# A change to a kernel

A Trainium2 kernel in Tile. Each change is traced through the code before it is run; then its result is given, and at the end why.

## The inputs

From the reference program:

~~~python
D_MODEL = 1024
BATCH = 1
SEQ = 256
DEPTH = 1
CTX_LEN = 256
GRID_W = 64
A_HEADS = 4
A_DK = 128
A_DV = 128
A_KW = A_HEADS * A_DK
A_VW = A_HEADS * A_DV
A_CHUNK = 64
B_WIDTH = 512
HYENA_ORDER = 2
HYENA_SHORT = 3
HYENA_EMB = 33
HYENA_BANDS = (HYENA_EMB - 1) // 2
HYENA_FFN = 64
HYENA_FAST_DECAY = 0.3
HYENA_SLOW_DECAY = 1.5
HYENA_TARGET = 1e-2
HYENA_SHIFT = 0.05
HYENA_L1_EPS = 1e-6
D_FF = 2816
N_MOD = 9
RMS_EPS = 1e-6
COL_V = 0
COL_FFW = COL_V + A_VW
COL_FBW = COL_FFW + A_KW
COL_Q = COL_FBW + A_KW
COL_G = COL_Q + A_KW
COL_HY = COL_G + A_VW
COL_MERGE = COL_HY + 3 * B_WIDTH
IN_COLS = COL_MERGE + 2 * D_MODEL
DEPTH_2 = 2
CHUNK = 64
SSD_HEAD_DIM = 64
SSD_WIDTH = D_MODEL // 2
SSD_HEADS = SSD_WIDTH // SSD_HEAD_DIM
SSD_GROUPS = 2
SSD_HPG = SSD_HEADS // SSD_GROUPS
SSD_STATE = 64
SSD_CONV = 4
SSD_XBC = SSD_WIDTH + 2 * SSD_GROUPS * SSD_STATE
RWKV_HEAD_DIM = 64
RWKV_WIDTH = D_MODEL // 4
RWKV_HEADS = RWKV_WIDTH // RWKV_HEAD_DIM
RWKV_DECAY_RANK = 32
def setup_inputs(seed=0):
    out = dict(first_inputs(seed))
    for name, value in second_inputs(seed + 1).items():
        if name != "x":
            out[name + "_2"] = value
    return out
def setup_inputs(seed=0):
    import zlib
    import numpy as np
    out = dict(_drawn_inputs(seed))
    spreads = {}
    factors = {'ctx': 5.38,
     'c_ctx': 4.169,
     'hgrn_lb_logits': 8.0,
     'hyena_conv_b': 4.546,
     'hyena_freq1': 3.112,
     'hyena_freq2': 4.166,
     'ssd_conv_b_2': 4.879,
     'ssd_norm_g_2': 4.275,
     'rwkv_w2_2': 3.471,
     'rwkv_a0_2': 5.182,
     'rwkv_ln_g_2': 8.0,
     'rwkv_ln_b_2': 6.212,
     'gla_b_a_2': 4.635,
     'gla_norm_g_2': 8.0,
     'moe_b_rg_2': 8.0,
     'moe_b_re_2': 5.254}
    for name, (base, spread) in spreads.items():
        noise = np.random.default_rng([zlib.crc32(name.encode()), seed]).standard_normal(out[name].shape)
        drawn = base * np.exp(spread * noise) if base else spread * noise
        out[name] = jnp.asarray(drawn.astype(out[name].dtype))
    for name, factor in factors.items():
        out[name] = (out[name] * factor).astype(out[name].dtype)
    return out
~~~

## The kernel

This version passes the check below. Parts that the changes do not touch are left out, as marked.

~~~python
import math
from contextlib import ExitStack
import numpy as np
import concourse.bass as bass
import concourse.tile as tile
from concourse import mybir
import concourse._compat as _compat
def _warn_once_fixed(msg, *args, **kwargs):
    pass
_compat.warn_once_per_call_stack = _warn_once_fixed
_compat.log.warn_once_per_call_stack = _warn_once_fixed
F32 = mybir.dt.float32
F32R = mybir.dt.float32r
I32 = mybir.dt.int32
U8 = mybir.dt.uint8
AF = mybir.ActivationFunctionType
OP = mybir.AluOpType
# ... lines 18 to 20 left out
T = 256
# ... lines 22 to 34 left out
def _pos_embed():
    q = D // 4
    om = (1.0 / (np.float32(10000.0) ** (np.arange(q, dtype=np.float32) / np.float32(q)))).astype(np.float32)
    rows = T // 64
# ... lines 39 to 45 left out
def _consts():
# ... lines 47 to 51 left out
    rows = [(2 * n + u, 1.0) for u in range(2)] + [(511 - 2 * n - u, -1.0) for u in range(2)]
# ... lines 53 to 57 left out
    tt = (np.arange(T, dtype=fp) / fp(T - 1)).astype(fp)
# ... lines 59 to 78 left out
    rows = np.arange(12)[None] * 128 + p[:, None]
# ... lines 80 to 84 left out
def _layout(inp):
# ... lines 86 to 90 left out
    vecs, off = [], 0
# ... lines 92 to 178 left out
def body(tc, I, out, dump=None, stop=99):
    nc = tc.nc
    V, S, G, PE, SP = _engines(nc)
    dump = dump or (lambda name, ap: None)
    def pool(es, name, bufs=1, space=None, side=None):
        kw = dict(space=space) if space is not None else {}
        if side:
            kw["side"] = side
        return es.enter_context(tc.tile_pool(name=name, bufs=bufs, reuse_waits="tile", **kw))
    es = ExitStack()
    with es:
# ... lines 190 to 194 left out
        split = pool(one, "split", 4)
        small = pool(one, "small", 2)
        ps = pool(one, "ps", 1, PSUM)
        ones = const.tile([128, 256], F32, name="ones")
        V.memset(ones, 1.0)
        vec = const.tile([128, I["vec"].shape[1]], F32, name="vec")
        ident = const.tile([128, 128], F32, name="ident")
# ... lines 202 to 210 left out
        eps6, eps5, eps12, eps64 = (eps[:, i:i + 1] for i in range(4))
        def vcol(name, i=0):
            o, n = VEC[name]
            return vec[:, o + i:o + i + 1]
# ... lines 215 to 251 left out
        def mod_round(r):
            pm = ps.tile([128, 512], F32, name="pm", bufs=1)
# ... lines 254 to 269 left out
            pt = ps.tile([128, 4, 4, 2], F32, name="misc", bufs=1)
# ... lines 271 to 294 left out
        def rms_scale(x):
# ... lines 296 to 301 left out
            rs = small.tile([128, 256], F32, name="rs", bufs=2)
# ... lines 303 to 319 left out
        def half_ffn(work, hx, idx, mi, between=None):
            n = 256 * len(hx)
            mg = small.tile([128, 8, 2], F32, name="mg")
            for g in range(NG):
# ... lines 324 to 330 left out
                hh = work.tile([128, 2, 512], F32R, name="hh")
                hl = work.tile([128, 2, 512], F32R, name="hl")
                for f in range(2):
                    pg = ps.tile([128, 512], F32, name="pg", bufs=2)
# ... lines 335 to 344 left out
                    p = ps.tile([128, 512], F32, name="pd", bufs=2)
# ... lines 346 to 376 left out
            p = ps.tile([128, 512], F32, name="pd", bufs=2)[:64, :256]
            PE.matmul(p, w1, zt, start=True, stop=True)
            sin_of(h1, p, hv(0), hv(1), (a, n))
            p = ps.tile([128, 512], F32, name="pd", bufs=2)[:64, :256]
# ... lines 381 to 388 left out
                    p = ps.tile([128, 512], F32, name="pg", bufs=2)
# ... lines 390 to 396 left out
                pn = ps.tile([128, 512], F32, name="pd", bufs=2)
# ... lines 398 to 415 left out
        with ExitStack() as e1:
# ... lines 417 to 419 left out
            with ExitStack() as e2:
# ... lines 421 to 429 left out
                rs = [rms_scale(x) for x in (hT, hc)]
# ... lines 431 to 445 left out
        with ExitStack() as e1:
# ... lines 447 to 488 left out
                    p = ps.tile([128, 512], F32, name="pg", bufs=2)
# ... lines 490 to 494 left out
            for c in range(2, 6):
                w = w_in(c)
                dr, hs_ = divmod(c - 2, 2)
                hh = slice(2 * hs_, 2 * hs_ + 2)
# ... lines 499 to 521 left out
                pt = ps.tile([128, 4, 128], F32, name="misc", bufs=1)
# ... lines 523 to 535 left out
            st = hgp.tile([128, 2, 4, 256], F32, name="st")
            ks = hgp.tile([128, 4, 256], F32, name="qk", bufs=4)
            V.tensor_add(ks, kx[:, 0], kx[:, 1])
            for tt in range(2):
                p = ps.tile([128, 4, 128], F32, name="pu", bufs=2)
                tk = slice(128 * tt, 128 * tt + 128)
# ... lines 542 to 544 left out
            for lv in range(8):
# ... lines 546 to 559 left out
                for tt in range(2):
                    p = ps.tile([128, 4, 128], F32, name="pu", bufs=2)
                    tk = slice(128 * tt, 128 * tt + 128)
# ... lines 563 to 577 left out
                p = ps.tile([128, 256], F32, name="pd", bufs=2)
# ... lines 579 to 603 left out
            for h in range(2):
                hh = slice(2 * h, 2 * h + 2)
# ... lines 606 to 638 left out
                    pe, po = (ps.tile([128, 512], F32, name="pd", bufs=2) for _ in range(2))
# ... lines 640 to 681 left out
                    p = ps.tile([128, 256], F32, name="pg", bufs=2)
# ... lines 683 to 687 left out
            hpool = pool(es, "hpool", side="right")
            hk = hpool.tile([128, 2, 1024], F32, name="hk")
# ... lines 690 to 700 left out
            yh, yl = ahi[:, :, 256:], alo[:, :, 256:]
# ... lines 702 to 717 left out
                    p = ps.tile([128, 256], F32, name="pd", bufs=2)
# ... lines 719 to 730 left out
        with ExitStack() as e1:
# ... lines 732 to 738 left out
            cen, rs, r2, nrm = (hp.tile([128, 256], F32, name=n) for n in ("cen", "rs2", "r2", "nrm"))
            p = sum_d(sq_w, 256)
            pc = sum_d(None, 256, lambda k: hT[:, k], "pu")
            S.activation(cen, pc[:, :256], AF.Copy)
            S.activation(rs, p[:, :256], AF.Ln, bias=eps6)
            S.activation(r2, rs, AF.Exp, scale=-1.0)
            S.activation(rs, rs, AF.Exp, scale=-0.5)
# ... lines 746 to 750 left out
            S.activation(nrm, nrm, AF.Ln, bias=eps5)
            S.activation(nrm, nrm, AF.Exp, scale=-0.5)
            V.tensor_mul(nrm, nrm, rs)
        act.close()
        one.close()
        if stop <= 3:
            tail.close()
            return
        ringa = pool(es, "ringa", 3)
        lnp = pool(es, "lnp")
        pb = pool(es, "psb", 1, PSUM)
        big = lambda: pb.tile([128, 1024], F32, name="big", bufs=2)
        bank = lambda n="pg": pb.tile([128, 512], F32, name=n, bufs=2)
        cf = const.tile([128, 536], F32, name="cf")
        SP.dma_start(cf, I["cf"])
        strict, incl, blk = cf[:, :128], cf[:, 128:256], cf[:, 256:384]
        smask = cf[:, :256].rearrange("p (u t) -> p u t", u=2)
        iota, w8 = cf[:, 384:448], cf[:, 448:456]
        rowc, lim, prs = cf[:, 456:468], cf[:, 468:516], cf[:, 516:532]
        hmask = cf[:, 532:536]
        CW = -math.exp(-0.5)
        V.tensor_sub(lvl[:, 1], lvl[:, 1], lvl[:, 0])
        cm = lnp.tile([128, 2, 6, 64], U8, name="cm")
        idc = lnp.tile([128, 64], F32, name="idc")
        for b in range(2):
# ... lines 776 to 807 stand in the diff
            mx = pool(mxs, "mx")
            vc = lambda n, i=0: vcol(f"{n}{l}", i)
            fl = lambda x: x.rearrange("p a t -> p (a t)")
            yh = mx.tile([128, 8, 256], F32R, name="yh")
            yl = mx.tile([128, 8, 256], F32R, name="yl")
            misc = mx.tile([128, 256], F32, name="miscp")
            sde = ExitStack()
            ax = pool(sde, "ax")
            ah = ax.tile([128, 8, 256], F32R, name="ah")
            al = ax.tile([128, 8, 256], F32R, name="al")
            if l == 0:
                x, nrm = hT
                for k in range(8):
                    V.scalar_tensor_tensor(x[:, k], x[:, k], vcol("ln_in_g", k), nrm, op0=OP.mult, op1=OP.mult)
                    S.activation(ah[:, k], x[:, k], AF.Identity, bias=vcol("ln_in_b", k))
                    V.scalar_tensor_tensor(al[:, k], x[:, k], vcol("ln_in_b", k), ah[:, k].bitcast(F32),
                                           op0=OP.add, op1=OP.subtract)
                    G.tensor_scalar(x[:, k], x[:, k], vcol("ln_in_b", k), None, op0=OP.add)
                dump("hn", x)
                for tt in range(2):
                    for kq in range(2):
                        p = bank("pd")
                        for k in range(4):
                            PE.transpose(p[:, 128 * k:128 * k + 128], x[:, 4 * kq + k, 128 * tt:128 * tt + 128], ident)
                        S.activation(hk[:, tt, 512 * kq:512 * kq + 512], p, AF.Copy)
                rwfree()
            else:
                for kq in range(4):
                    p = bank("pd").rearrange("p (k t) -> p k t", k=2)
                    for k in range(2):
                        for tt in range(2):
                            PE.transpose(p[:, k, 128 * tt:128 * tt + 128],
                                         hk[:, tt, 128 * (2 * kq + k):128 * (2 * kq + k) + 128], ident)
# ... lines 841 to 846 left out
            def wsp(t):
                r = []
                for h in range(2):
# ... lines 850 to 853 left out
                    for e, x in ((V, slice(0, 640)), (G, slice(640, 1024))):
                        e.tensor_tensor(lo[:, x], c[:, x], hi[:, x].bitcast(F32), op=OP.subtract)
                    r.append((hi, lo))
                return lambda o, n=128: tuple(x[:, o % 1024:o % 1024 + n] for x in r[o // 1024])
            def slot(c):
                t = ringa.tile([128, 2048], F32, name="wa")
                SP.dma_start(t, I["w_in2"][l, c])
                with ExitStack() as es_:
                    for i in last if c < 2 else ():
                        es_.enter_context(tc.issue_after(i.ins))
                    return wsp(t)
            def proj(w, j):
                p = bank("pg")[:, :256]
# ... lines 867 to 869 left out
            def y_split(t, c):
                S.activation(yh[:, c], t, AF.Copy)
                V.tensor_sub(yl[:, c], t, yh[:, c].bitcast(F32))
            sd = pool(sde, "sd")
            gl = pool(sde, "gl")
            rwe = ExitStack()
            rw = pool(rwe, "rw", side="right")
# ... lines 877 to 879 left out
            wr = lnp.tile([128, 8, 36], F32, name="wr")
            S.dma_start(wr, I["w_r"][l])
            rb = lnp.tile([128, 36], F32, name="rb")
            wrg = lnp.tile([128, 8, 36], F32, name="wrg")
            def router_weights():
                p = bank("pd")
                o = VEC[f"sm{l}"][0] + 2
                PE.matmul(p[:, :36], vec[:36, o:o + 1].to_broadcast([36, 128]), ident[:36, :36], start=True, stop=False)
                for k in range(8):
# ... lines 889 to 894 stand in the diff
            gg_, er, kk, rwv = (rw.tile([128, 2, 256], F32, name=n) for n in ("gg_", "er", "kk", "rwv"))
            wag, wag2 = wg_[:, 0], wg_[:, 1]
            S.dma_start(wag2, I["wag2"][l])
            wa2 = gl.tile([16, 128], F32, name="wa2")
            S.dma_start(wa2, I["wa2"][l])
            rwp = {}
            def shift(p, i, o):
                S.activation(o, p, AF.Identity, scale=omu[:, i:i + 1])
                V.scalar_tensor_tensor(o[:, 1:], p[:, :255], vc("mu", i), o[:, 1:], op0=OP.mult, op1=OP.add)
# ... lines 904 to 906 left out
            def g_rw():
# ... lines 908 to 910 left out
                S.activation(misc, proj(w, 1), AF.Copy)
# ... lines 912 to 914 left out
                for n, i in (("k", 0), ("r", 1), ("v", 2)):
# ... lines 916 to 920 left out
                    if i == 0:
                        for a, b, o in ((0, 32, sg), (32, 64, ai), (64, 128, gg_)):
                            p = bank("pd").rearrange("p (j t) -> p j t", j=2)
                            for j in range(2):
                                PE.matmul(p[:, j], wag2[a:b, 128 * j:128 * j + 128], wag[a:b], start=True, stop=True)
                                if o is sg:
                                    S.activation(sg[:, j], p[:, j], AF.Sigmoid, bias=vc("w0", j))
                                elif o is ai:
                                    S.activation(ai[:, j], p[:, j], AF.Sigmoid, bias=vc("a0", j))
# ... lines 930 to 1040 left out
                for tt in range(2):
                    gs = kk[:, tt]
# ... lines 1043 to 1104 left out
            rows = sd.tile([128, 256], F32, name="rows")
            rt = sd.tile([128, 2, 128], F32, name="rt")
# ... lines 1107 to 1140 left out
            def g_sd():
# ... lines 1142 to 1175 left out
                for c in range(2):
                    py = bank("pg").rearrange("p (c t) -> p c t", c=2)
                    for hp_ in range(2 * c, 2 * c + 2):
# ... lines 1179 to 1189 left out
                        for h in range(2):
# ... lines 1191 to 1194 left out
                            xs = slice(64 * hd, 64 * hd + 64)
# ... lines 1196 to 1221 left out
            def g_gate():
                lg = gl.tile([128, 256], F32, name="kg")
# ... lines 1224 to 1241 left out
            def g_gl():
# ... lines 1243 to 1256 left out
                for tt in range(2):
                    p = bank("pg")[:, :256]
                    tk = slice(128 * tt, 128 * tt + 128)
# ... lines 1260 to 1270 left out
                for lv in range(-1, 8):
# ... lines 1272 to 1287 left out
                    if lv < 7:
# ... lines 1289 to 1292 left out
                        mk = lvl[:, 0, lv].unsqueeze(1).rearrange("p a (n u h) -> p a u n h", u=2, h=h)[:, :, 1]
                        for tt in range(2):
                            V.copy_predicated(up(sa)[:, :, 64 // h * tt:64 // h * (tt + 1)],
                                              mk.to_broadcast([128, 4, 64 // h, h]),
# ... lines 1297 to 1302 left out
                og = qx[:, 0:2]
                p = bank("pd").rearrange("p (j t) -> p j t", j=2)
                for hd in range(4):
                    j, h = divmod(hd, 2)
                    hs = slice(64 * h, 64 * h + 64)
                    c = slice(64 * hd, 64 * hd + 64)
# ... lines 1309 to 1311 left out
                S.activation(og, p, AF.Copy)
                sq = q8[:, 0:2]
                S.activation(sq, og, AF.Square)
                p = bank("pd")
                PE.matmul(p, blk, fl(sq), start=True, stop=True)
                S.activation(fl(sq), p, AF.Ln, scale=1.0 / 64, bias=eps6)
                S.activation(sq, sq, AF.Exp, scale=-0.5)
                V.tensor_mul(gg, gg, sq)
                for j in range(2):
                    V.scalar_tensor_tensor(og[:, j], og[:, j], vc("gnorm", j), gg[:, j], op0=OP.mult, op1=OP.mult)
                y_split(og, slice(6, 8))
                dump(f"yg{l}", og)
                yield
            gens = {"r": g_rw(), "s": g_sd(), "g": g_gl(), "d": g_dt(), "a": g_gate()}
# ... lines 1326 to 1350 stand in the diff
                    w = wsp(t)
                    p = [bank(("pg", "pd")[s % 2])[:, :256] for tt in range(2)]
                    for h, tt in ((0, 0), (0, 1), (1, 0), (1, 1)) if s < 3 else ((0, 0), (1, 0), (0, 1), (1, 1)):
                        tk = slice(128 * tt, 128 * tt + 128)
                        for k in range(4 * h, 4 * h + 4):
                            mm3(p[tt], (yh[:, k, tk], yl[:, k, tk]), w(256 * k, 256), k == 0, k == 7)
# ... lines 1357 to 1400 stand in the diff
            e4 = lambda x: x.rearrange("p a (g e) -> p a g e", g=4)
            o8 = lambda x: x.unsqueeze(3).to_broadcast([128, 2, 4, 8])
            ge, ee = lg[:, :, 32:], e4(lg[:, :, :32])
            def first_max(x, shape, w, name):
                mxv, km = (rt.tile(shape[:-1], F32, name=name + n) for n in "ml")
                key, oh = (rt.tile(shape, F32, name=name + n) for n in "ko")
                wide = lambda t: t.unsqueeze(len(shape) - 1).to_broadcast(shape)
                V.tensor_reduce(mxv, x, axis=AX.X, op=OP.max)
                V.tensor_tensor(key, x, wide(mxv), op=OP.is_equal)
                V.tensor_tensor(key, key, w, op=OP.mult)
                V.tensor_reduce(km, key, axis=AX.X, op=OP.max)
                V.tensor_tensor(oh, key, wide(km), op=OP.is_equal)
                return mxv, oh
            w48 = w8.unsqueeze(1).unsqueeze(1).to_broadcast([128, 2, 4, 8])
            m1, oh1 = first_max(ee, [128, 2, 4, 8], w48, "e1")
            gm, ohg = first_max(ge, [128, 2, 4], w8[:, 4:].unsqueeze(1).to_broadcast([128, 2, 4]), "g")
            e2 = t48("e2")
            V.scalar_tensor_tensor(e2, oh1, -1e30, ee, op0=OP.mult, op1=OP.add)
            m2, oh2 = first_max(e2, [128, 2, 4, 8], w48, "e2")
            sm = rt.tile([128, 2, 32], F32, name="sm_")
            o12 = t48("o12")
            V.tensor_add(o12, oh1, oh2)
            V.tensor_tensor(e4(sm), o12, o8(ohg), op=OP.mult)
            p = bank("pd")
            PE.matmul(p[:, :32], strict, sm[:, 0], start=True, stop=True)
            PE.matmul(p[:, 32:64], ones[:, :128], sm[:, 0], start=True, stop=False)
            PE.matmul(p[:, 32:64], strict, sm[:, 1], start=False, stop=True)
            pm = mp.tile([128, 2, 32], F32, name="pm")
            V.scalar_tensor_tensor(pm, p[:, :64].rearrange("p (a e) -> p a e", a=2), 1.0, sm, op0=OP.add, op1=OP.mult)
            gt = mp.tile([128, 2, 32], F32, name="gt")
            key = mp.tile([128, 48], F32, name="key")
            novf = mp.tile([128, 1], I32, name="novf")
            def gates():
                gx_, d4 = t4("gx"), t4("d4")
                gw, dd, g1, g2 = sc("gw"), sc("dd"), sc("g1"), sc("g2")
                V.tensor_tensor(gx_, ge, gm.unsqueeze(2).to_broadcast([128, 2, 4]), op=OP.subtract)
                S.activation(gx_, gx_, AF.Exp)
                V.tensor_sub(d4, m2, m1)
                V.tensor_mul(d4, d4, ohg)
                V.tensor_reduce(dd, d4, axis=AX.X, op=OP.add)
                S.activation(dd, dd, AF.Exp)
# ... lines 1442 to 1446 left out
                for o, w in ((oh1, g1), (oh2, g2)):
                    V.tensor_tensor(o, o, w.unsqueeze(3).to_broadcast([128, 2, 4, 8]), op=OP.mult)
                V.tensor_add(o12, oh1, oh2)
                V.tensor_tensor(e4(gt), o12, o8(ohg), op=OP.mult)
                p2 = bank("pd")
                for tt in range(2):
                    PE.matmul(p2[:, :32], ones[:, :128], sm[:, tt], start=tt == 0, stop=tt == 1)
                c16 = rt.tile([128, 16, 1], F32, name="c16")
                V.tensor_reduce(c16, p2[:, :32].rearrange("p (a e) -> p a e", e=2), axis=AX.X, op=OP.max)
                fl48 = rt.tile([128, 48], F32, name="fl48")
                V.tensor_tensor(fl48.rearrange("p (r a) -> p r a", r=3),
                                c16.rearrange("p a o -> p o a").to_broadcast([128, 3, 16]),
                                lim.rearrange("p (r a) -> p r a", r=3), op=OP.is_gt)
# ... lines 1460 to 1574 stand in the diff
                                        m16.to_broadcast([128, 2, 16]), op=OP.mult)
                        V.tensor_reduce(dst[:, tt], tp, axis=AX.X, op=OP.add)
                V.tensor_scalar(pp.rearrange("p a e o -> p (a e o)"), pp.rearrange("p a e o -> p (a e o)"), off[:, 0],
                                None, op0=OP.subtract)
# ... lines 1579 to 1585 stand in the diff
                    t = slot_tile(rings, f"d{c % 9}")
                    G.indirect_dma_start(out=t, out_offset=None, in_=moe_rows,
# ... lines 1588 to 1601 stand in the diff
            dump(f"mix{l}", hk)
            if stop <= 4 + 2 * l:
                m[0].close()
                return
            last = moe(l, *m)
            if stop <= 5 + 2 * l:
                return
TABLES = {"natural_log_exp_and_others": (AF.Ln, AF.Exp), "sigmoid_and_others": (AF.Sigmoid, AF.Tanh),
          "exp_and_others": (AF.Exp, AF.Tanh)}
def _tables(nc):
    cur = nc.cur_bb.bb.instructions
    known = {f for t in TABLES.values() for f in t}
    for block in nc.main_func.blocks:
        ins = block.instructions
        fs = [(i, x.func) for i, x in enumerate(ins)
              if getattr(x, "func", None) in known | {AF.Silu, AF.Sin}]
        put, on, j = [], (), 0
        for j, (i, f) in enumerate(fs):
            if f in on:
                continue
            run = lambda t: next((m for m, (_, g) in enumerate(fs[j:]) if g not in t), len(fs))
            name = max(TABLES, key=lambda n: run(TABLES[n]))
            on = TABLES[name] if f in known else ()
            if on:
                put.append((i, name))
        for i, name in reversed(put):
            nc.scalar.preload_act_table_set(name)
            ins.insert(i, cur.pop())
def build(nc, arrays, dumps=None, stop=99, only=None):
    I = {}
    for k, v in arrays.items():
        I[k] = nc.dram_tensor(f"in_{k}_dram", v.shape, mybir.dt.from_np(v.dtype), kind="ExternalInput").ap()
    out = nc.dram_tensor("out_0_dram", (1, 256, 1024), F32, kind="ExternalOutput").ap()
    def dump(name, ap):
        if dumps is None or (only and name not in only):
            return
        o = nc.dram_tensor("dump_" + name, tuple(ap.shape), F32, kind="ExternalOutput").ap()
        dumps.append(name)
        nc.sync.dma_start(o, ap)
# ... lines 1641 to 1652 left out
~~~

## The check

Each version is built for the chip and then run in the instruction-level simulator with its race detector on. The run must end, and the outputs must be finite and agree with the reference within bounds. A version can fail by a data race, a semaphore race, a deadlock, NaN or inf, wrong values, a read of memory that it has not written, or a refusal by the build. The simulator fills memory that was never written with NaN and refuses most reads of bytes that still belong to an earlier tile. Tile gives a tile its slot at its first write; tiles of one tag take their slots in the order in which the code first writes them, while other ready work may be reordered; a deadlock over slots is found when the kernel is built. The race detector takes semaphore waits and drains, with what follows from them, as order. Queue order serves between TensorE's matmuls and transposes, except in the row-tile case below; on another engine it does not order a compute instruction's write after an earlier compute instruction's read, whatever the distance. It also counts as data races, when nothing orders them, two engines on one PSUM bank and 32-partition quadrant, reads included; two matmuls from different row tiles of one tiling mode into one bank and quadrant; and two Pool instructions in which different Q7 cores both read or both write the same 16 partitions, the cores being counted from each operand's start partition. A wait on an engine's compute instruction covers its earlier compute instructions. Most reads of SBUF or PSUM bytes last written under another tensor's name are refused, padding included.

## Change 1, to the kernel above

~~~diff
--- before.py
+++ after.py
@@ -776,32 +776,34 @@
             r = slice(64 * b, 64 * b + 64)
             G.tensor_copy(cm[r], lvl[r, :, :6, r])
             G.tensor_copy(idc[r], ident[r, r])
+        def stats(x):
+            st = lnp.tile([128, 4, 6], F32, name="lnst", bufs=2)
+            mv = lnp.tile([128, 4], F32, name="lnmv", bufs=2)
+            for c in range(4):
+                V.bn_stats(st[:, c], x[:, 256 * c:256 * c + 256])
+            V.bn_aggr(mv[:, :2], st.rearrange("p c s -> p (c s)"))
+            S.activation(mv[:, 2:3], mv[:, 1:2], AF.Ln, bias=eps5)
+            return mv, S.activation(mv[:, 2:3], mv[:, 2:3], AF.Exp, scale=-0.5)
         def norm(x, o, gb=None):
             for tt in range(2):
-                st = lnp.tile([128, 4, 6], F32, name="lnst", bufs=2)
-                mv = lnp.tile([128, 4], F32, name="lnmv", bufs=2)
-                for c in range(4):
-                    V.bn_stats(st[:, c], x[:, tt, 256 * c:256 * c + 256])
-                V.bn_aggr(mv[:, :2], st.rearrange("p c s -> p (c s)"))
-                S.activation(mv[:, 2:3], mv[:, 1:2], AF.Ln, bias=eps5)
-                ia = S.activation(mv[:, 2:3], mv[:, 2:3], AF.Exp, scale=-0.5)
+                mv, ia = stats(x[tt])
                 if gb is None:
-                    iv = V.tensor_scalar(o[:, tt], x[:, tt], mv[:, 0:1], mv[:, 2:3], op0=OP.subtract, op1=OP.mult)
+                    iv = V.tensor_scalar(o[:, tt], x[tt], mv[:, 0:1], mv[:, 2:3], op0=OP.subtract, op1=OP.mult)
                 else:
-                    V.scalar_tensor_tensor(x[:, tt], x[:, tt], mv[:, 0:1], gb[0], op0=OP.subtract, op1=OP.mult)
-                    iv = V.scalar_tensor_tensor(o[:, tt], x[:, tt], mv[:, 2:3], gb[1], op0=OP.mult, op1=OP.add)
+                    V.scalar_tensor_tensor(o[:, tt], x[tt], mv[:, 0:1], gb[0], op0=OP.subtract, op1=OP.mult)
+                    iv = V.scalar_tensor_tensor(o[:, tt], o[:, tt], mv[:, 2:3], gb[1], op0=OP.mult, op1=OP.add)
+                if gb is not None:
+                    SP.dma_start(out[0, 128 * tt:128 * tt + 128], o[:, tt])
             return ia, iv
         def lnrow(t, l, i):
             r = I["lnrow"]
             SP.dma_start(t, bass.AP(tensor=r.tensor, offset=r.offset + (4 * l + i) * 1024, ap=[[0, 128], [1, 1024]]))
             return t
-        RINGS = ("d8 a b0 b1 b2 b3 d7 d6 d5 b4 d4 d3 d2 d1 d0 a a c0 e0").split()
-        ROUND = RINGS[:12] + ["h"] + RINGS[12:]
-        ring_of = lambda i: RINGS[i] if i < len(RINGS) else ROUND[(i - len(RINGS)) % len(ROUND)]
+        RINGS = ("d8 a b0 b1 b2 b3 d7 d6 d5 b4 d4 d3 d2 d1 d0 a a c0 c1 c2 c3 m0").split()
         def slots(es_, name, n, **kw):
             return {f"{name}{i}": pool(es_, f"ring{name}{i}", 1, **kw) for i in range(n)}
         def slot_tile(rs, n):
-            return rs[n].tile([128, 2048], F32, name="hk" if n == "h" else "w" + n)
+            return rs[n].tile([128, 2048], F32, name="w" + n)
         def mixer(l, hT, rwfree, last):
             mxs = ExitStack()
             sp_ = pool(mxs, "split4", 3)
@@ -889,6 +891,11 @@
                     PE.matmul(p[:, :36], vcol(f"ln1_b{l}", k).to_broadcast([128, 128]), wr[:, k], start=False, stop=k == 7)
                 S.activation(rb, p[:, :36], AF.Copy)
                 V.tensor_tensor(wrg, wr, vcols(f"ln1_g{l}").unsqueeze(2).to_broadcast([128, 8, 36]), op=OP.mult)
+                p = bank("pd")
+                for k in range(8):
+                    PE.matmul(p[:, :36], ones[:, :128], wrg[:, k], start=k == 0, stop=k == 7)
+                V.scalar_tensor_tensor(wrg, p[:, :36].unsqueeze(1).to_broadcast([128, 8, 36]), -1.0 / 1024, wrg,
+                                       op0=OP.mult, op1=OP.add)
             omu = rw.tile([128, 7], F32, name="omu")
             V.tensor_scalar(omu, vcols(f"mu{l}"), -1.0, 1.0, op0=OP.mult, op1=OP.add)
             wg_ = rw.tile([128, 2, 256], F32, name="kt_")
@@ -1326,25 +1333,27 @@
             mes = ExitStack()
             def rw_done():
                 rwe.close()
-                mr = pool(mes, "mr", side="right")
-                acc = mr.tile([128, 2, 1024], F32, name="acc")
+                rs = slots(mes, "m", 1, side="right")
                 if l:
+                    t = slot_tile(rs, "m0")
                     for i, op in ((2, OP.mult), (3, OP.add)):
-                        r = lnrow(acc[:, i - 2], 0, i)
+                        r = lnrow(t[:, 1024 * (i - 2):1024 * (i - 1)], 0, i)
                         for tt in range(2):
                             for c in range(4):
                                 c = slice(256 * c, 256 * c + 256)
                                 G.tensor_tensor(hk[:, tt, c], hk[:, tt, c], r[:, c], op=op)
-                rows = [lnrow(acc[:, i], l, i) for i in range(2)]
-                return acc, rows, slots(mes, "b", 5, side="right")
+                rs.update(slots(mes, "b", 5, side="right"))
+                return rs
             done = None
             for step in ORDER + "r" + "sg" * 20:
                 if next(gens[step], "end") == "end" and step == "r" and not done:
                     done = rw_done()
-            acc, rows, rings = done
+            rings = done
             sde.close()
             rings.update(slots(mes, "d", 9, side="right"), a=ringa)
             def out_proj():
+                xT = slot_tile(rings, "m0").rearrange("p (k t) -> p k t", k=8)
+                pr_, px = big(), big()
                 for s in range(4):
                     t = slot_tile(rings, "a")
                     SP.dma_start(t, I["w_out2"][l, s])
@@ -1357,44 +1366,35 @@
                     for tt in range(2):
                         c = hk[:, tt, 256 * s:256 * s + 256]
                         V.scalar_tensor_tensor(c, c, 4 ** 0.25, p[tt], op0=OP.mult, op1=OP.add)
+                    q = px[:, 512 * (s % 2):512 * (s % 2) + 512]
+                    for tt in range(2):
+                        tk = slice(128 * tt, 128 * tt + 128)
+                        for k in range(2):
+                            PE.transpose(q[:, 256 * tt + 128 * k:256 * tt + 128 * k + 128],
+                                         hk[:, tt, 256 * s + 128 * k:256 * s + 128 * k + 128], ident)
+                        i, o = q[:, 256 * tt:256 * tt + 256].rearrange("p (k t) -> p k t", k=2), xT[:, 2 * s:2 * s + 2, tk]
+                        if tt:
+                            V.tensor_copy(o, i)
+                        else:
+                            S.activation(o, i, AF.Copy)
+                        for k in (2 * s, 2 * s + 1):
+                            PE.matmul(pr_[:, 512 * tt:512 * tt + 36], xT[:, k, tk], wrg[:, k], start=k == 0, stop=k == 7)
+                return pr_
             router_weights()
-            out_proj()
+            pr_ = out_proj()
             mxs.close()
-            return mes, rings, acc, rows, wrg, rb
-        def moe(l, mes, rings, acc, rows, wrg, rb):
-            nonlocal hk
-            rings.update(slots(mes, "c", 1), h=hpool)
-            mpa = pool(mes, "mpa")
+            return mes, rings, pr_, rb
+        def moe(l, mes, rings, pr_, rb):
+            rings.update(slots(mes, "c", 4))
             mp = pool(mes, "mp")
-            norm(hk, hk)
-            kh = mpa.tile([128, 2, 1024], F32R, name="kh")
-            kl = mpa.tile([128, 2, 1024], F32R, name="kl")
+            rt = pool(mes, "rt")
+            lg = rt.tile([128, 2, 36], F32, name="lgt")
             for tt in range(2):
-                S.activation(kh[:, tt], hk[:, tt], AF.Copy)
-                V.tensor_sub(kl[:, tt], hk[:, tt], kh[:, tt].bitcast(F32))
-            rp = ExitStack()
-            mp2 = []
-            rt = pool(rp, "rt")
-            pr_ = bank("pg")
-            for tt in range(2):
-                xT = rt.tile([128, 8, 128], F32, name="xT", bufs=2)
-                for q in range(2):
-                    p = bank("pd").rearrange("p (k t) -> p k t", k=4)
-                    for k in range(4):
-                        PE.transpose(p[:, k], hk[:, tt, 128 * (4 * q + k):128 * (4 * q + k) + 128], ident)
-                    if q:
-                        V.tensor_copy(xT[:, 4 * q:4 * q + 4], p)
-                    else:
-                        S.activation(xT[:, 4 * q:4 * q + 4], p, AF.Copy)
-                for k in range(8):
-                    PE.matmul(pr_[:, 36 * tt:36 * tt + 36], xT[:, k], wrg[:, k], start=k == 0, stop=k == 7)
-            for tt in range(2):
-                G.tensor_mul(hk[:, tt], hk[:, tt], rows[0])
-                G.tensor_add(hk[:, tt], hk[:, tt], rows[1])
-            dump(f"x1{l}", hk)
-            lg = rt.tile([128, 2, 36], F32, name="lgt")
-            V.tensor_tensor(lg, pr_[:, :72].rearrange("p (a e) -> p a e", a=2), rb.unsqueeze(1).to_broadcast([128, 2, 36]),
-                            op=OP.add)
+                mv, _ = stats(hk[:, tt])
+                V.scalar_tensor_tensor(lg[:, tt], pr_[:, 512 * tt:512 * tt + 36], mv[:, 2:3], rb, op0=OP.mult, op1=OP.add)
+                V.tensor_scalar(mv[:, 3:4], mv[:, 0:1], -1.0, None, op0=OP.mult)
+                S.activation(hk[:, tt], hk[:, tt], AF.Identity, bias=mv[:, 3:4])
+                S.activation(hk[:, tt], hk[:, tt], AF.Copy, scale=mv[:, 2:3])
             t4 = lambda n: rt.tile([128, 2, 4], F32, name=n)
             t48 = lambda n: rt.tile([128, 2, 4, 8], F32, name=n)
             sc = lambda n: rt.tile([128, 2, 1], F32, name=n)
@@ -1460,115 +1460,165 @@
                 V.tensor_tensor_scan(key, ones[:, :48], fl48, 0.0, op0=OP.mult, op1=OP.add)
                 V.tensor_copy(novf, key[:, 47:48])
                 V.tensor_mul(key, key, fl48)
-                rp.close()
-                mp2.append(pool(mes, "mp2"))
-                rings.update(slots(mes, "e", 1, side="right"))
                 dump(f"gt{l}", gt)
                 dump(f"pm{l}", pm)
-            wide = lambda x, n: x.unsqueeze(3).to_broadcast([128, 2, n, 64])
+            wide = lambda x: x.unsqueeze(3).to_broadcast([128, 2, 2, 64])
             f1 = lambda x: x.rearrange("p e c -> p (e c)")
-            def gather(slots, n):
-                oh = mp.tile([128, 2, 4, 64], F32R, name="oh_")[:, :, :n]
-                V.tensor_tensor(oh, iota.unsqueeze(1).unsqueeze(1).to_broadcast([128, 2, n, 64]), wide(slots, n), op=OP.is_equal)
-                xs = mpa.tile([128, 8, 256], F32, name="xs_")
-                nk = 16 // n
-                for k0 in range(0, 8, nk):
-                    px = big().rearrange("p (k c) -> p k c", k=nk)
-                    for k in range(nk):
-                        d = slice(128 * (k0 + k), 128 * (k0 + k) + 128)
-                        for i, (x, tt) in enumerate(((kh, 0), (kl, 0), (kh, 1), (kl, 1))):
-                            PE.matmul(px[:, k], x[:, tt, d], f1(oh[:, tt]), start=i == 0, stop=i == 3)
-                    for k in range(nk):
-                        o, g_, b_ = xs[:, k0 + k, :64 * n], vcol(f"ln1_g{l}", k0 + k), vcol(f"ln1_b{l}", k0 + k)
+            acc = [big() for _ in range(2)]
+            last = None
+            def run(f, fixed=True):
+                nonlocal last
+                with tc.issue_after(last) if last is not None and fixed else ExitStack():
+                    last = f().ins
+            def tokens(slots, gate):
+                oh = mp.tile([128, 2, 2, 64], F32, name="oh_", bufs=2)
+                V.tensor_tensor(oh, iota.unsqueeze(1).unsqueeze(1).to_broadcast([128, 2, 2, 64]), wide(slots), op=OP.is_equal)
+                xs = mp.tile([128, 8, 128], F32, name="xs_")
+                def half(h):
+                    px = bank("pd").rearrange("p (k c) -> p k c", k=4)
+                    for k in range(4):
+                        c = 4 * h + k
+                        for tt in range(2):
+                            i = PE.matmul(px[:, k], hk[:, tt, 128 * c:128 * c + 128], f1(oh[:, tt]), start=tt == 0, stop=tt == 1)
+                        g_, b_ = vcol(f"ln1_g{l}", c), vcol(f"ln1_b{l}", c)
                         if k % 2:
-                            V.tensor_scalar(o, px[:, k], g_, b_, op0=OP.mult, op1=OP.add)
+                            V.tensor_scalar(xs[:, c], px[:, k], g_, b_, op0=OP.mult, op1=OP.add)
                         else:
-                            S.activation(o, px[:, k], AF.Identity, scale=g_, bias=b_)
-                return oh, xs
-            def expert_pair(oh, xs, gate, wsl, then, first=False):
-                og = mp.tile([128, 2, 2, 64], F32, name="og_")
-                G.tensor_tensor(og, oh.bitcast(F32), wide(gate, 2), op=OP.mult)
-                pgu = []
-                for m in range(2):
-                    p = bank("pg")
-                    for hf in range(2):
-                        w = [wsl(m, e, hf) for e in range(2)]
-                        for k in range(4):
-                            for e in range(2):
-                                i = PE.matmul(p[64 * e:64 * e + 64], xs[:, 4 * hf + k, 64 * e:64 * e + 64],
+                            S.activation(xs[:, c], px[:, k], AF.Identity, scale=g_, bias=b_)
+                    return i
+                def places():
+                    og = mp.tile([128, 2, 2, 64], F32, name="og_")
+                    G.tensor_tensor(og, oh, wide(gate), op=OP.mult)
+                    return og
+                return xs, half, places
+            def scatter(c, sl, yh, yl, first=False, final=True):
+                def f():
+                    for tt in range(2):
+                        o = acc[tt][:, 512 * c:512 * c + 512]
+                        PE.matmul(o, sl[:, tt], yh, start=first, stop=False)
+                        i = PE.matmul(o, sl[:, tt], yl, start=False, stop=final)
+                    return i
+                return f
+            def expert_pair(tk, wsl, late=None, nxt=lambda: None, head=(), fixed=True, first=False, final=True):
+                xs, _, places = tk
+                og = places()
+                do = lambda f: run(f, fixed)
+                pgu = [bank("pg"), bank("pg")]
+                def gate_up(m, hf):
+                    w = [wsl(m, e, hf) for e in range(2)]
+                    for k in range(4):
+                        for e in range(2):
+                            i = PE.matmul(pgu[m][64 * e:64 * e + 64], xs[:, 4 * hf + k, 64 * e:64 * e + 64],
                                           w[e][:, 512 * k:512 * k + 512], start=hf + k == 0, stop=hf + k == 4)
-                    pgu.append(p)
-                with tc.issue_after(i.ins):
-                    nxt = then()
-                pt = bank("pd").rearrange("p (a t) -> p a t", a=4)
-                for tt in range(2):
-                    PE.transpose(pt[:, tt], f1(og[:, tt]), ident)
+                    return i
+                for hf in range(2):
+                    if head:
+                        do(lambda: head(hf))
+                    do(lambda: gate_up(0, hf))
+                hh = mp.tile([128, 512], F32, name="hh_")
+                S.activation(hh, pgu[0], AF.Silu)
+                for hf in range(2):
+                    do(lambda: gate_up(1, hf))
+                V.tensor_mul(hh, hh, pgu[1])
+                if late:
+                    do(late)
+                ph = bank("pg").rearrange("p (a t) -> p a t", a=4)
+                def turn_hidden():
+                    for f in range(4):
+                        i = PE.transpose(ph[:, f], hh[:, 128 * f:128 * f + 128], ident)
+                    return i
+                do(turn_hidden)
+                ht = mp.tile([128, 512], F32, name="hh_").rearrange("p (f t) -> p f t", f=4)
+                V.tensor_copy(ht[:, :2], ph[:, :2])
+                S.activation(ht[:, 2:], ph[:, 2:], AF.Copy)
+                pt = bank("pg").rearrange("p (a t) -> p a t", a=4)
+                def turn_slots():
+                    for tt in range(2):
+                        i = PE.transpose(pt[:, tt], f1(og[:, tt]), ident)
+                    return i
+                do(turn_slots)
+                nx = nxt()
+                if nx:
+                    for h in range(2):
+                        do(lambda: nx[1](h))
                 gs = mp.tile([128, 1], F32, name="gs_")
                 sl = mp.tile([128, 2, 128], F32R, name="sl_")
                 V.tensor_reduce(gs, pt[:, :2].rearrange("p a t -> p (a t)"), axis=AX.X, op=OP.add)
                 V.tensor_scalar(sl, pt[:, :2], 0.0, None, op0=OP.is_gt)
-                hh = mp2[0].tile([128, 512], F32, name="hh_")
-                S.activation(hh, pgu[0], AF.Silu)
-                V.tensor_mul(hh, hh, pgu[1])
-                p = bank("pd").rearrange("p (a t) -> p a t", a=4)
-                for f in range(4):
-                    PE.transpose(p[:, f], hh[:, 128 * f:128 * f + 128], ident)
-                ht = mp2[0].tile([128, 512], F32, name="hh_").rearrange("p (f t) -> p f t", f=4)
-                V.tensor_copy(ht, p)
-                p = big()
-                for c in range(2):
+                pd = []
+                def down(c):
+                    p = bank("pd")
                     w = [wsl(2, e, c) for e in range(2)]
-                    cs_ = slice(512 * c, 512 * c + 512)
                     for f in range(4):
                         for e in range(2):
-                            PE.matmul(p[64 * e:64 * e + 64, cs_], ht[:, f, 64 * e:64 * e + 64],
-                                      w[e][:, 512 * f:512 * f + 512], start=f == 0, stop=f == 3)
-                for c in range(2):
-                    cs_ = slice(512 * c, 512 * c + 512)
-                    yh = mp2[0].tile([128, 512], F32R, name="yh_")
-                    yl = mp2[0].tile([128, 512], F32R, name="yl_")
-                    S.activation(yh, p[:, cs_], AF.Copy, scale=gs)
-                    V.scalar_tensor_tensor(yl, p[:, cs_], gs, yh.bitcast(F32), op0=OP.mult, op1=OP.subtract)
-                    for tt in range(2):
-                        p_ = bank("pd")
-                        PE.matmul(p_, sl[:, tt], yh, start=True, stop=False)
-                        PE.matmul(p_, sl[:, tt], yl, start=False, stop=True)
-                        if first:
-                            V.scalar_tensor_tensor(acc[:, tt, cs_], hk[:, tt, cs_], 4 ** 0.25, p_, op0=OP.mult, op1=OP.add)
-                        else:
-                            V.tensor_add(acc[:, tt, cs_], acc[:, tt, cs_], p_)
-                return nxt
-            ox = gather(pm[:, :, :4], 4)
+                            i = PE.matmul(p[64 * e:64 * e + 64], ht[:, f, 64 * e:64 * e + 64],
+                                          w[e][:, 512 * f:512 * f + 512], start=f == 0, stop=f == 3)
+                    pd.append(p)
+                    return i
+                def leave(c):
+                    yh = mp.tile([128, 512], F32R, name="yh_")
+                    yl = mp.tile([128, 512], F32R, name="yl_")
+                    S.activation(yh, pd[c], AF.Copy, scale=gs)
+                    V.scalar_tensor_tensor(yl, pd[c], gs, yh.bitcast(F32), op0=OP.mult, op1=OP.subtract)
+                    return scatter(c, sl, yh, yl, first, final)
+                do(lambda: down(0))
+                now = leave(0)
+                do(lambda: down(1))
+                do(now)
+                return leave(1), nx
+            cnt = 0
+            def next_slot():
+                nonlocal cnt
+                cnt += 1
+                return slot_tile(rings, RINGS[(cnt - 1) % len(RINGS)])
+            tk = tokens(pm[:, :, :2], gt[:, :, :2])
             gates()
+            late = None
             for pr in range(16):
+                e2_ = slice(2 * pr + 2, 2 * pr + 4)
                 def wsl(m, e, hf):
-                    t = slot_tile(rings, ring_of(12 * pr + 4 * m + 2 * hf + e))
+                    t = next_slot()
                     SP.dma_start(t, I["moe"][l, 2 * pr + e, m, hf])
                     return t
-                j, e0 = pr % 2, 2 * pr
-                more = lambda: gather(pm[:, :, e0 + 2:e0 + 6], 4) if j and pr < 15 else None
-                ox = expert_pair(ox[0][:, :, 2 * j:2 * j + 2], ox[1][:, :, 128 * j:128 * j + 128],
-                                 gt[:, :, e0:e0 + 2], wsl, more, pr == 0) or ox
+                late, nx = expert_pair(tk, wsl, late, lambda: tokens(pm[:, :, e2_], gt[:, :, e2_]) if pr < 15 else None,
+                                       () if pr else tk[1], True, pr == 0, pr == 15)
+                tk = nx
+                if pr == 1:
+                    t, u = next_slot(), next_slot().rearrange("p (a d) -> p a d", a=2)
+                    rows = [lnrow(t[:, 1024 * i:1024 * i + 1024], l, i) for i in range(2)]
+                    for tt in range(2):
+                        G.tensor_mul(u[:, tt], hk[:, tt], rows[0])
+                        G.tensor_add(u[:, tt], u[:, tt], rows[1])
+                        S.activation(u[:, tt], u[:, tt], AF.Copy, scale=4 ** 0.25)
+                if pr == 2:
+                    def residual():
+                        for tt in range(2):
+                            for c in range(2):
+                                c = slice(512 * c, 512 * c + 512)
+                                i = PE.matmul(acc[tt][:, c], ident, u[:, tt, c], start=False, stop=False)
+                        return i
+                    run(residual)
+            run(late)
             if l:
                 t = slot_tile(rings, "b0")
                 rows = [lnrow(t[:, 1024 * i:1024 * i + 1024], l, 2 + i) for i in range(2)]
-            ctr = mp2[0].tile([128, 1], F32, name="ctr")
+            ctr = mp.tile([128, 1], F32, name="ctr")
             V.memset(ctr, 0.0)
             moe_rows = I["moe"].rearrange("l e m h p f -> (l e m h p) f")
             n = nc.values_load(novf[0:1, 0:1], min_val=0, max_val=12)
             with tc.For_i(0, n) as _:
                 V.tensor_scalar(ctr, ctr, 1.0, None, op0=OP.add)
-                s48 = mp2[0].tile([128, 3, 16], F32, name="s48")
+                s48 = mp.tile([128, 3, 16], F32, name="s48")
                 V.tensor_scalar(s48.rearrange("p r a -> p (r a)"), key, ctr, None, op0=OP.is_equal)
-                off = mp2[0].tile([128, 1, 1], F32, name="off")
-                t48 = mp2[0].tile([128, 48], F32, name="t48")
+                off = mp.tile([128, 1, 1], F32, name="off")
+                t48 = mp.tile([128, 48], F32, name="t48")
                 V.tensor_mul(t48, s48.rearrange("p r a -> p (r a)"), lim)
                 V.tensor_reduce(off[:, 0], t48, axis=AX.X, op=OP.add)
-                m16 = mp2[0].tile([128, 1, 16], F32, name="m16")
+                m16 = mp.tile([128, 1, 16], F32, name="m16")
                 V.tensor_add(m16[:, 0], s48[:, 0], s48[:, 1])
                 V.tensor_add(m16[:, 0], m16[:, 0], s48[:, 2])
-                tp = mp2[0].tile([128, 2, 16], F32, name="tp")
-                pp, gp = mp2[0].tile([128, 2, 2, 1], F32, name="pp"), mp2[0].tile([128, 2, 2, 1], F32, name="gp")
+                tp = mp.tile([128, 2, 16], F32, name="tp")
+                pp, gp = mp.tile([128, 2, 2, 1], F32, name="pp"), mp.tile([128, 2, 2, 1], F32, name="gp")
                 for src, dst in ((pm, pp), (gt, gp)):
                     for tt in range(2):
                         V.tensor_tensor(tp, src[:, tt].rearrange("p (a e) -> p e a", e=2),
@@ -1579,7 +1629,7 @@
                 V.tensor_mul(tp[:, 0], m16[:, 0], prs)
                 V.tensor_reduce(off[:, 0], tp[:, 0], axis=AX.X, op=OP.add)
                 V.tensor_scalar(off[:, 0], off[:, 0], 1536.0, float(l * 32 * 768), op0=OP.mult, op1=OP.add)
-                ri = mp2[0].tile([128, 12], I32, name="ri")
+                ri = mp.tile([128, 12], I32, name="ri")
                 V.tensor_scalar(ri, rowc, off[:, 0], None, op0=OP.add)
                 def wsl2(m, e, hf):
                     c = (3 * e + m) * 2 + hf
@@ -1588,14 +1638,11 @@
                                          in_offset=bass.IndirectOffsetOnAxis(ap=ri[:, c:c + 1], axis=0))
                     return t
                 one_ = lambda x: x.rearrange("p a e o -> p a (e o)")
-                expert_pair(*gather(one_(pp), 2), one_(gp), wsl2, lambda: None)
-            hk = hpool.tile([128, 2, 1024], F32, name="hk")
-            last = norm(acc, hk, rows if l else None)
-            if l == 1:
-                for tt in range(2):
-                    SP.dma_start(out[0, 128 * tt:128 * tt + 128], hk[:, tt])
+                tk = tokens(one_(pp), one_(gp))
+                expert_pair(tk, wsl2, None, lambda: None, tk[1], False)[0]()
+            end = norm(acc, hk, rows if l else None)
             mes.close()
-            return last
+            return end
         last = ()
         for l in range(2):
             m = mixer(l, (hT, nrm), tail.close, last)
~~~

### Trace

1. The hunks in order.
   - `stats(x)` is split out of `norm`, on tags `lnst`/`lnmv` (2 slots). `norm` now indexes `x[tt]`, scales into `o`, and stores to `out` when `gb` is given.
   - `RINGS` becomes 22 names; `"h"` and `"e"` go.
   - `router_weights` adds a column-sum matmul and rewrites `wrg`.
   - `rw_done` uses ring `m0` in place of `acc`/`rows`.
   - `out_proj` takes two `big()` tiles, transposes `hk` to `xT` in `m0`, and accumulates the router product in `pr_`.
   - `moe` drops `kh`/`kl`/`mpa`/`mp2`, keeps `rt` open, accumulates all experts in PSUM (`acc`), and fixes TensorE order with `run`.
   - The overflow loop and the final norm follow.

2. Router algebra. The old logits were LN(x)·(gW) plus a bias. The ones matmul over eight k puts the column sum of gW on every partition. `-1.0 / 1024` times it, plus `wrg`, gives gW − colsum/1024. Then x·`wrg` = x·gW − mean·colsum, and `lg` = that times `mv[:, 2:3]` plus `rb`. This equals the old form apart from rounding. The vector instruction has one PSUM input and one SBUF input, written in place element for element, so it is legal.

3. PSUM space. `pb` holds `big` 2×2 banks, `pg` 2, `pd` 2, which is 8. `pr_` and `px` fill both `big` slots, and `acc` takes two more tiles later. Does that deadlock? `px` is last read by the s=3 copies and `pr_` by the two `lg` instructions, both ahead of the first `scatter`. In layer 1 `pr_`/`px` wait for `acc`, whose last reader is `norm` in layer 0. No printed use of `big()` falls between. It closes.

4. Accumulation bits in `out_proj`. `pr_[:, 512 * tt:...]` puts tt=0 and tt=1 in different banks. Each group starts at k=0 (s=0) and ends at k=7 (s=3). The transposes between go to `px`, and `mm3` writes `pg`/`pd`. The Trainium skill's PSUM page says a first matmul clears only the bank it writes, so the open groups survive. At s=0, tt=0, columns 0..255 of `q` are read by ScalarE while tt=1 transposes write columns 256..511 of that bank, and then VectorE reads. This is one tile and one bank between engines, which Tile serialises.

5. `xT` indices. At s=1, k=0 the source columns 256..383 land in `xT[:, 2]`, so d-block 2. At s=3, k=1 columns 896..1023 land in block 7. The matmul reads block k for `(2 * s, 2 * s + 1)` just after the copies, so every byte read is written. `m0` in layer 1 first holds the lnrow tile `t`, read by Pool. `xT` is a second tile of tag `wm0` and waits for it. `wrg` is complete because `router_weights()` precedes `out_proj()`.

6. Normalising `hk`. `mv[:, 3:4]` = −mean exists in a 4-wide tile. Identity with that bias, then Copy with scale rstd, gives (x−mean)·rstd. Gamma and beta are then applied per d in `half` by `vcol`, where d is the partition, and by `rows` for the residual `u`. Layer 0's final norm uses `gb=None`, with ln2's affine applied by `rw_done` in layer 1 through `lnrow(..., 0, i)`; layer 1 passes rows. The output store then occurs only for l=1. Correct.

7. Space. Old bytes: c 8192, e 8192, mpa 24576, mp 4864, mp2 6912, total 52736, with `mr` 8192 beside. New: c 32768; mp = oh 2048, xs 4096, og 1024, gs 32, sl 1024, hh/yh/yl 6144, pm/gt/key/novf 736, loop tiles 768, total 15872; rt's printed tiles about 2784. Total 51424, with m0 8192 beside. That is below the old total by about 1.3 KiB; the left-out lines of `gates` show no large tile. Pools on each side still close last in, first out.

8. Ring slots. `RINGS` has 9 d, 5 b, 3 a, 4 c and 1 m0 = 22, and `a` has 3 buffers. pr=0 uses indices 0–11; pr=1 uses 12–21, 0, 1; then `t` is index 2 (b0) and `u` index 3 (b1). pr=2 uses 4–15 and the residual runs after it. pr=3 uses 16–21 and 0–5, whose b1 waits for the residual, already earlier in TensorE order. No cycle.

9. Single-slot `mp` tiles under fixed TensorE order. Order for a middle pair: gate_up ×4 (with `late` after), turn_hidden, turn_slots, half ×2, down(0), down(1), `now`.
   - `xs_`: the next pair's tile is written by `half`, after all gate_up reads.
   - `hh_`: `ht` waits for turn_hidden; the next `hh` waits for down(1).
   - `yh_`/`yl_`: `leave(1)` needs `now` finished, and `now` was issued before. The next `leave(0)` needs `late`, run before it.
   - `sl_`: the next write follows turn_slots, after `late`.
   - `og_` is read by turn_slots before the next `places`; `oh_` has two slots.
   Banks: `pg` goes pgu[0], pgu[1], `ph`, `pt`, each waiting on an earlier reader. `pd` goes half, half, down, down. At pr=0 `head` precedes each gate_up half. No cycle.

10. Accumulating into `acc`. pr=0: `first=True` on the `sl`·`yh` matmul for each (tt, c), four separate banks. c=1 of pr=0 is `late`, run inside pr=1, and the residual comes after pr=2, so every bank is started. Does the overflow loop go wrong by adding after `final=True`? On the chip it does not: the PSUM page states that the last flag has no effect and bits stay set until the next first matmul in that bank, and no other first matmul writes there while `acc` is in use. `run(late)` precedes the loop, and the loop calls the returned `scatter` itself. Sum closes: experts plus 4^0.25·x1.

11. Operands and Python names. `hk`, `oh`, `xs`, `ident`, `u` are all F32; `sl`, `yh`, `yl` all F32R. `acc[tt]` spans two banks and is read whole by VectorE with SBUF partners only; the advanced page allows multi-bank reads. Pool touches only SBUF. `gate_up` writes two column halves with K=128, so no row tiles are mixed. `last` is local to `moe` and nonlocal in `run`; `end` is returned to the caller with `.ins` objects. `nx` None at pr=15 and in the loop skips `half`. `gates()` writes `gt` before `places` reads it.

12. Shared reads of one bank by VectorE and ScalarE: `ph` halves into `ht`, and `px[:, k]` alternating. Each is within one tile, so Tile orders the pair. `mv` column 2 is ScalarE-written and read by VectorE under tracked dependencies.

13. Weighing. No fault was found on the printed lines. The riskiest new access is the whole-expert accumulation in `acc` across layers of open and closed groups, closed on the chip by `start=first` per bank and by the fact that, apart from the residual, nothing else writes those banks while `acc` is in use. Remaining doubt lies in router rounding near ties and in left-out lines. The forecast is a pass.

Verdict before the run: it passes the check (chance of passing: 81 in 100).

### Result

The version passed the check.

## Why change 1 passed

A near version deadlocked:

~~~text
DeadlockException: Deadlock detected!
Tile wb1_11275 (needed by I-11276, InstDMACopy from kernel.py::1581) is waiting for a slot of tag 'wb1' (without tag= or offset=, a tile's tag is its name) of pool 'ringb1' (bufs=1); all of that tag's slots are held by wb1_11019.
Tile wb0_11497 (needed by I-11498, InstDMACopy from kernel.py::1581) is waiting for a slot of tag 'wb0' (without tag= or offset=, a tile's tag is its name) of pool 'ringb0' (bufs=1); all of that tag's slots are held by wb0_11273.
[cut]
~~~

From that version to this one:

~~~diff
--- before.py
+++ after.py
@@ -1354,5 +1354,5 @@
             def out_proj():
                 xT = slot_tile(rings, "m0").rearrange("p (k t) -> p k t", k=8)
-                pr_ = big()
+                pr_, px = big(), big()
                 for s in range(4):
                     t = slot_tile(rings, "a")
@@ -1367,11 +1367,11 @@
                         c = hk[:, tt, 256 * s:256 * s + 256]
                         V.scalar_tensor_tensor(c, c, 4 ** 0.25, p[tt], op0=OP.mult, op1=OP.add)
-                    q = big()
+                    q = px[:, 512 * (s % 2):512 * (s % 2) + 512]
                     for tt in range(2):
                         tk = slice(128 * tt, 128 * tt + 128)
                         for k in range(2):
-                            PE.transpose(q[:, 512 * tt + 128 * k:512 * tt + 128 * k + 128],
+                            PE.transpose(q[:, 256 * tt + 128 * k:256 * tt + 128 * k + 128],
                                          hk[:, tt, 256 * s + 128 * k:256 * s + 128 * k + 128], ident)
-                        i, o = q[:, 512 * tt:512 * tt + 256].rearrange("p (k t) -> p k t", k=2), xT[:, 2 * s:2 * s + 2, tk]
+                        i, o = q[:, 256 * tt:256 * tt + 256].rearrange("p (k t) -> p k t", k=2), xT[:, 2 * s:2 * s + 2, tk]
                         if tt:
                             V.tensor_copy(o, i)
@@ -1591,5 +1591,5 @@
                         G.tensor_add(u[:, tt], u[:, tt], rows[1])
                         S.activation(u[:, tt], u[:, tt], AF.Copy, scale=4 ** 0.25)
-                if pr == 3:
+                if pr == 2:
                     def residual():
                         for tt in range(2):
~~~

The tightest place is `u`, which borrows a weight slot. The first two pairs draw 24 slots; `t` then takes `b0` and `u` takes `b1`. `pr == 2` draws indices 4–15 of `RINGS`. `pr == 3` draws 16–21 and then 0–5, so its ninth and tenth loads, the weights of `down(0)`, want `b0` and `b1` again.

Each of those pools has one buffer. `u` is last read by `residual()`, and `run` puts every TensorE block behind the previous one through `tc.issue_after(last)`. With `if pr == 2:` the residual precedes every block of pair 3 that reads its weights, so `b1` is free when `down(0)` needs it.

With `if pr == 3:` the residual stands behind pair 3's `down(0)`, which needs a weight in `b1`, which `u` holds until the residual. The message fits: `wb1_11275` waits and `wb1_11019` holds, likely `u`. `wb0_11497` waits behind `wb0_11273`, likely pair 3's other weight, loaded but not released. The rule comes from code and message: here `u`'s slot is released only after its last reader, and the code fixes that reader's place. The build finds the cycle, so no program results.

On a chip. No chip run of this version is shown, and a pass in the simulator leaves that open.

The trace in hindsight. The forecast was right. Step 8 decided it: it placed `t` in `b0` and `u` in `b1`, and saw that pair 3's `b1` "waits for the residual, already earlier in TensorE order". The near version breaks exactly that order. Step 13 names `acc` as the riskiest new access, while the near run shows the residual's place in the order to be at least as tight. Step 3 spoke only of printed uses of `big()`, and step 7 left the tiles in the left-out lines of `gates` open; the pass settles both for the build, along with the doubt over router ties in step 13 for the tested inputs.

To carry over. When a tile borrows a slot from a rotating weight ring and instruction order is fixed, count to the next load that wants the slot, and check that the borrower's last reader is ordered before the first instruction that needs that load.
